# A change to a kernel

A Trainium2 kernel in Tile. Each change is traced through the code before it is run; then its result is given, and at the end why.

## The inputs

From the reference program:

~~~python
D_MODEL = 1024
BATCH = 1
SEQ = 512
DEPTH = 2
N_MIXERS = 2
HEAD_DIM = 64
ATTN_HEADS = D_MODEL // HEAD_DIM
ATTN_WIDTH = ATTN_HEADS * HEAD_DIM
DILATED_GROUPS = ((128, 1), (512, 4), (2048, 16))
N_GROUPS_A = len(DILATED_GROUPS)
ATTN_IN_COLS = 3 * N_GROUPS_A * ATTN_WIDTH + ATTN_WIDTH
REL_BUCKETS = 32
REL_MAX_DIST = 2048
SSM_WIDTH = D_MODEL
SSM_GROUP = 16
SSM_N_GROUPS = SSM_WIDTH // SSM_GROUP
SSM_STATE = 64
N_ATTN_LAYERS = (DEPTH + 1) // 2
N_SSM_LAYERS = DEPTH // 2
EPS = 1e-6
NEG = -1e30
DEPTH_2 = 4
N_MIXERS_2 = 3
N_A = (DEPTH_2 + 2) // N_MIXERS_2
N_B = (DEPTH_2 + 1) // N_MIXERS_2
N_C = DEPTH_2 // N_MIXERS_2
DA_HEADS = 8
DA_HEAD_DIM = 64
DA_QK = 2 * DA_HEADS * DA_HEAD_DIM
DA_V = DA_HEADS * 2 * DA_HEAD_DIM
HG_EXPAND = 128
HG_HEADS = D_MODEL // HG_EXPAND
HG_KDIM = HG_EXPAND
HG_VDIM = D_MODEL // HG_HEADS
HG_FDIM = HG_HEADS * HG_KDIM
HG_CHUNK = 64
SW_Q_HEADS = 16
SW_KV_HEADS = 2
SW_HEAD_DIM = 64
SW_GROUP = SW_Q_HEADS // SW_KV_HEADS
def setup_inputs(seed=0):
    out = dict(first_inputs(seed))
    for name, value in second_inputs(seed + 1).items():
        if name != "x":
            out[name + "_2"] = value
    return out
def setup_inputs(seed=0):
    import zlib
    import numpy as np
    out = dict(_drawn_inputs(seed))
    spreads = {}
    factors = {'ssm_a_re': 8.0,
     'ssm_b_glu': 8.0,
     'hg_lower_bound_2': 8.0,
     'da_subln_2': 8.0,
     'hg_gnorm_2': 8.0,
     'sw_sinks_2': 8.0}
    for name, (base, spread) in spreads.items():
        noise = np.random.default_rng([zlib.crc32(name.encode()), seed]).standard_normal(out[name].shape)
        drawn = base * np.exp(spread * noise) if base else spread * noise
        out[name] = jnp.asarray(drawn.astype(out[name].dtype))
    for name, factor in factors.items():
        out[name] = (out[name] * factor).astype(out[name].dtype)
    return out
~~~

## The kernel

This version passes the check below. Parts that the changes do not touch are left out, as marked.

~~~python
import math
from contextlib import ExitStack
from itertools import chain
import numpy as np
import concourse.bass as bass
import concourse.tile as tile
from concourse import mybir
from concourse._compat import with_exitstack
F32 = mybir.dt.float32
F32R = mybir.dt.float32r
ACTF = mybir.ActivationFunctionType
ALU = mybir.AluOpType
AX = mybir.AxisListType
P = 128
S = 512
D = 1024
TB = S // P
KT = D // P
ALPHA = 8.0 ** 0.25
BIG = 1e30
def run(steps):
    for _ in steps:
        pass
def together(active, n):
    for _ in range(n):
        for g in list(active):
            if next(g, active) is active:
                active.remove(g)
        yield
def weave(main, fill, n, of, after=0):
    i = j = 0
    for _ in main:
        i += 1
        while j < n and j * of < (i - after) * n:
            j += 1
            next(fill, None)
class Core:
    def __init__(self, ctx, tc):
        self.tc = tc
        nc = self.nc = tc.nc
        def pool(name, bufs, **k):
            return ctx.enter_context(tc.tile_pool(name=name, bufs=bufs, **k))
        PS = bass.MemoryType.PSUM
        self.const = pool("const", 1)
        self.wraw = pool("wraw", 2)
        self.whi = pool("whi", 3)
        self.wlo = pool("wlo", 3)
        self.t2p = pool("t2p", 8)
        self.gp = pool("gp", 16)
        self.pp = None
        self.sm = pool("sm", 4)
        self.dram = pool("dram", 1, space=bass.MemoryType.DRAM)
        self.ps_mm = pool("ps_mm", 3, space=PS)
        self.ps_sc = pool("ps_sc", 2, space=PS)
        self.ps_tr = pool("ps_tr", 2, space=PS)
        self.ps_av = pool("ps_av", 1, space=PS)
        self.n = 0
        ones = self.const.tile([P, P], F32, name="ones")
        self.ident = self.const.tile([P, P], F32, name="ident")
        nc.gpsimd.memset(ones, 1.0)
        nc.gpsimd.affine_select(out=self.ident, in_=ones, pattern=[[-1, P]], compare_op=ALU.is_equal,
                                fill=0.0, base=0, channel_multiplier=1)
        self.mhalf = self.const.tile([P, 4], F32, name="mhalf")
        nc.gpsimd.memset(self.mhalf, -0.5)
        self.xh = self.const.tile([P, KT, S], F32R, name="xh")
        self.xl = self.const.tile([P, KT, S], F32R, name="xl")
        self.h = None
        self.bg = None
        self.ticks = 0
        self.ahead = None
    def open_tables(self):
        self.side = ExitStack()
        self.tb = self.side.enter_context(self.tc.tile_pool(name="tb", bufs=1, side="right"))
    def close_tables(self):
        while self.bg is not None:
            self.tick()
        self.side.close()
        self.pp = self.side.enter_context(self.tc.tile_pool(name="pp", bufs=6, side="right"))
    def tb1(self, shape, name, bufs=1, tag=None):
        return self.tb.tile(shape, F32, tag=tag or name, name=self.nm(name), bufs=bufs)
    def tick(self):
        self.ticks += 1
        if self.bg is None or self.ticks <= 1:
# ... lines 84 to 86 left out
    def nm(self, s):
        self.n += 1
        return f"{s}_{self.n}"
    def g(self, shape, dt=F32, name="g", pool=None):
        return (pool or self.gp).tile(shape, dt, tag="g", name=self.nm(name))
    def t2(self, shape, dt=F32, name="t"):
        return self.t2p.tile(shape, dt, tag="t2", name=self.nm(name))
    def small(self, shape, name, bufs=None):
        return self.sm.tile(shape, F32, tag=name, name=self.nm(name), bufs=bufs)
    def psum(self, shape, pool, name="ps"):
        return pool.tile(shape, F32, tag="ps", name=self.nm(name))
    def bcast(self, vec, name="bc"):
        t = self.g([P, vec.shape[0]], name=name, pool=self.pp)
        self.nc.sync.dma_start(out=t, in_=vec.partition_broadcast(P))
        return t
    def split(self, src, hi, lo):
        self.nc.scalar.copy(hi, src)
        self.nc.vector.tensor_tensor(out=lo, in0=src, in1=hi.bitcast(F32), op=ALU.subtract)
    def chunk(self, pieces, kt, cols):
# ... lines 106 to 116 stand in the diff
        self.split(raw, hi, lo)
        return hi, lo
    def mm3(self, ps, a, b, start, stop):
        nc = self.nc
        nc.tensor.matmul(ps, lhsT=a[0], rhs=b[0], start=start, stop=False)
        nc.tensor.matmul(ps, lhsT=a[0], rhs=b[1], start=False, stop=False)
        nc.tensor.matmul(ps, lhsT=a[1], rhs=b[0], start=False, stop=stop)
    def xT(self, k, sl):
        return self.xh[:, k, sl], self.xl[:, k, sl]
    def projF(self, *a, **k):
        run(self.projF_steps(*a, **k))
    def projF_steps(self, pieces, cols, epi, X=None):
        X = X or self.xT
        wh, wl = self.chunk(pieces, KT, cols)
        for m in range(cols // P):
            ps = self.psum([P, S], self.ps_mm, "mm")
            ms = slice(m * P, m * P + P)
            for k in range(KT):
                self.mm3(ps, (wh[:, k, ms], wl[:, k, ms]), X(k, slice(0, S)), k == 0, k == KT - 1)
                if k == KT // 2 - 1:
                    yield
            epi(m, ps)
# ... lines 139 to 141 left out
    def projF_halves_steps(self, ws, epis):
        ch = [self.chunk(w if isinstance(w, list) else [w], KT, 256) for w in ws]
        pss = [[self.psum([P, S], pool, "mm") for m in range(2)] for pool in (self.ps_sc, self.ps_mm)]
        for hf in range(2):
            ts = slice(hf * 256, hf * 256 + 256)
            for c in range(2):
                for m in range(2):
                    ms = slice(m * P, m * P + P)
                    for k in range(KT):
                        self.mm3(pss[c][m][:, ts], (ch[c][0][:, k, ms], ch[c][1][:, k, ms]), self.xT(k, ts),
                                 k == 0, k == KT - 1)
# ... lines 153 to 155 left out
    def projT(self, *a):
        run(self.projT_steps(*a))
    def projT_steps(self, w, epi):
        toks = [slice(i * P, i * P + P) for i in range(TB)]
        wh, wl = self.chunk([w], KT, 256)
        for tp in range(2):
            ps = self.psum([P, 2, 256], self.ps_mm, "mm")
            for j in range(2):
                for k in range(KT):
                    self.mm3(ps[:, j, :], self.xT(k, toks[2 * tp + j]), (wh[:, k, :], wl[:, k, :]),
                             k == 0, k == KT - 1)
                if j == 0:
                    yield
            epi(tp, ps)
            yield
    def down(self, *a, **k):
        run(self.down_steps(*a, **k))
    def down_steps(self, X, w, epi):
        ch = [self.chunk([w[:, n * 512:n * 512 + 512]], 4, 512) for n in range(2)]
        for tb in range(TB):
            for n in range(2):
                ps = self.psum([P, 512], self.ps_mm, "mm")
                for k in range(4):
                    self.mm3(ps, X(k, slice(tb * P, tb * P + P)), (ch[n][0][:, k, :], ch[n][1][:, k, :]),
                             k == 0, k == 3)
                epi(tb, n, ps)
                yield
    def trans(self, out, in_):
        n = in_.shape[0]
        self.nc.tensor.transpose(out, in_, self.ident[:n, :n])
    def to_x(self, src, tb, qs=(0, 1)):
        for q in qs:
            ps = self.psum([P, 4, P], self.ps_tr, "tr")
            for j in range(4):
                k = q * 4 + j
                self.trans(ps[:, j, :], src[:, k * P:(k + 1) * P])
            sl = (slice(None), slice(q * 4, q * 4 + 4), slice(tb * P, tb * P + P))
            self.split(ps, self.xh[sl], self.xl[sl])
    def exp_ln_tables(self):
        self.tc.keep_in_program_order(self.nc.scalar.preload_act_table_set("natural_log_exp_and_others"))
    def sigmoid(self, out, x):
        A = self.nc.scalar.activation
        A(out=out, in_=x, func=ACTF.Exp, scale=-1.0)
        A(out=out, in_=out, func=ACTF.Ln, bias=1.0)
        A(out=out, in_=out, func=ACTF.Exp, scale=-1.0)
# ... lines 201 to 203 left out
    def rstd(self, out, var, eps):
        n = var.shape[1]
# ... lines 206 to 209 left out
        st = self.small([P, 2, 6], "bnst")
# ... lines 211 to 215 left out
    def mean_sq(self, x, out):
        junk = self.t2([P, 512], name="sq")
        self.nc.scalar.activation(out=junk, in_=x, func=ACTF.Square, scale=1.0 / 32, accum_out=out)
    def rms_rstd(self, x, ms=None):
        if ms is None:
            ms = self.small([P, 2], "ms")
            for c in range(2):
                self.mean_sq(x[:, c * 512:(c + 1) * 512], ms[:, c:c + 1])
        rs = self.small([P, 1], "rs")
        ve = self.small([P, 1], "ve1")
        self.nc.vector.tensor_scalar(out=ve, in0=ms[:, 0:1], scalar1=ms[:, 1:2], scalar2=1e-6, op0=ALU.add, op1=ALU.add)
        self.nc.gpsimd.tensor_tensor(out=rs, in0=ve, in1=self.mhalf[:, :1], op=ALU.pow)
        return rs
    def layer_norm(self, x, gb, bb):
        nc = self.nc
        mv = self.moments(x)
        rs = self.small([P, 1], "rs")
# ... lines 233 to 246 stand in the diff
        def epi(tb, n, ps):
            self.residual(tb, n, ps, False)
            if n == 1:
                self.layer_norm(self.h[tb], gb, bb)
# ... lines 251 to 296 stand in the diff
        nc.sync.dma_start(out=pt, in_=p.rearrange("(b p) c -> p b c", p=P))
        ph, pl = self.g([P, 2, S], F32R, "ph"), self.g([P, 2, S], F32R, "pl")
        for k in range(2):
            ps = self.psum([P, TB, P], self.ps_sc, "tr")
            for tb in range(TB):
                self.trans(ps[:, tb, :], pt[:, tb, k * P:k * P + P])
            self.split(ps.rearrange("p b t -> p (b t)"), ph[:, k, :], pl[:, k, :])
        return ph, pl
    def ple_product(self, ph, pl, w_ple):
        wh, wl = self.chunk([w_ple], 2, 1024)
        e = [self.g([P, D], name="ple") for _ in range(TB)]
        for tb in range(TB):
            ts = slice(tb * P, tb * P + P)
            for n in range(2):
                ns = slice(n * 512, n * 512 + 512)
                ps = self.psum([P, 512], self.ps_sc, "mm")
                for k in range(2):
                    self.mm3(ps, (ph[:, k, ts], pl[:, k, ts]), (wh[:, k, ns], wl[:, k, ns]), k == 0, k == 1)
                self.nc.scalar.copy(e[tb][:, ns], ps)
# ... lines 316 to 335 stand in the diff
        nc.gpsimd.memset(rb[32:33, :], 1.0)
        nc.scalar.dma_start(out=rb[0:32, :], in_=rel_bias)
        oh = self.g([33, L], name="oh")
        nc.scalar.dma_start(out=oh, in_=onehot)
        return rb, oh, L
    def bias_vectors(self, rb, oh, L):
        nc = self.nc
        v = self.g([16, L], name="bv")
        for c in range(0, L, 512):
            n = min(512, L - c)
            ps = self.psum([16, n], self.ps_av)
            nc.tensor.matmul(ps, lhsT=rb, rhs=oh[:, c:c + n], start=True, stop=True)
            nc.vector.tensor_copy(v[:, c:c + n], ps)
        d = self.dram.tile([32, 16, L], F32, name=self.nm("bvd"))
        nc.sync.dma_start(out=d.rearrange("r h l -> h r l"), in_=v[:, None, :].to_broadcast([16, 32, L]))
        return d
    def bias_tile(self, out, d, h0, nh, off, n):
        L = d.shape[2]
        src = d[0, h0:h0 + nh, 0:n]
        for a in range(0, P, 32):
            self.nc.sync.dma_start(out=out[a:a + 32], in_=bass.AP(tensor=src.tensor, offset=src.offset + off - a,
                                                                  ap=[[16 * L - 1, 32], [L, nh], [1, n]]))
    def pair_scores(self, products, bias, lo, nm, l, seed):
        nc = self.nc
        ps = self.psum([P, 2, 256], self.ps_sc, "sc")
        s = self.t2([P, 2, 256], name="s")
        for e in range(2):
            products(e, ps[:, e, :])
            nc.vector.tensor_tensor_reduce(out=s[:, e, lo:], in0=ps[:, e, :256 - lo], in1=bias[:, e, lo:], scale=1.0,
                                           scalar=seed[:, e:e + 1] if seed is not None else 3e38,
                                           op0=ALU.add, op1=ALU.min, accum_out=nm[:, e:e + 1])
            nc.scalar.activation(out=s[:, e, lo:], in_=s[:, e, lo:], func=ACTF.Exp, scale=-1.0,
                                 bias=nm[:, e:e + 1], accum_out=l[:, e:e + 1])
        return s
    def pair_turn(self, s, lo, copy):
        ps = self.psum([P, 2, 2, P], self.ps_tr, "tr")
        bs = range(lo // P, 2)
# ... lines 373 to 375 left out
        pt = self.t2([P, 2, 2, P], name="pt")
        copy(pt[:, :, lo // P:, :], ps[:, :, lo // P:, :])
        return pt
    def attend_pairs(self, n, scores, lo, values):
        s, pt = {}, {}
        for i in range(n + 2):
# ... lines 382 to 384 left out
            if 0 <= j < n:
                pt[j] = self.pair_turn(s.pop(j), lo(j), self.nc.vector.tensor_copy if j % 2 else self.nc.scalar.copy)
            j = i - 2
            if 0 <= j < n:
                values(j, pt.pop(j))
            yield
    def dilated(self, w_in, d1, g_out, rest):
# ... lines 392 to 400 left out
        def project_v(qd, g, t):
            t["v", g] = V = self.g([P, TB, 256], name="v")
            if g == 0:
                yield from self.projT_steps(col(2, 0, qd),
                                            lambda tp, ps: nc.scalar.copy(V[:, 2 * tp:2 * tp + 2, :], ps))
                return
            def epi(m, ps):
                vt = self.t2([P, 4, P], name="vt")
                nc.scalar.copy(vt, view(ps, g))
                def turn():
                    pv = self.psum([P, TB, P], self.ps_tr, "tr")
                    for r in range(4):
                        self.trans(pv[:, r, :], vt[:, r, :])
                    (nc.scalar.copy if m else nc.vector.tensor_copy)(V[:, :, m * P:m * P + P], pv)
                late.append(turn)
            yield from self.projF_steps([col(2, g, qd)], 256, epi)
        def with_late(steps):
            while True:
                n = len(late)
                if next(steps, steps) is steps:
# ... lines 421 to 423 left out
                del late[:n]
                yield
        def project_q(qd, g, t):
            t["q", g] = Q = [self.g([P, 2, S], name="q") for _ in range(2)]
# ... lines 428 to 430 left out
            def epi(m, ps):
                for e in range(2):
                    r = slice(64 * e, 64 * e + 64)
                    nc.scalar.mul(dst(Q[m][r], e, g), view(ps[r], g), -0.125)
            yield from self.projF_steps([col(0, g, qd)], 256, epi)
        def project_k(qd, g, t):
            t["k", g] = K = self.g([P, 2, S], name="k")
            yield from self.projF_steps([col(1, g, qd)], 256,
                                        lambda m, ps: nc.vector.tensor_copy(dst(K, m, g), view(ps, g)))
        def project_z(qd, t):
            t["z"] = zs = self.g([P, 2, S], name="zs")
# ... lines 442 to 446 left out
        def attend(qd, g, t):
# ... lines 448 to 453 left out
            def scores(i):
                u, m = divmod(i, 2)
                us, hs = slice(u * P, u * P + P), slice(2 * m, 2 * m + 2)
                def products(e, ps):
                    if g == 0:
                        k0 = max(0, u - 1) * P
                        nc.tensor.matmul(ps[:, :u * P + P - k0], lhsT=t["q", 0][m][:, e, us],
                                         rhs=t["k", 0][:, m, k0:u * P + P], start=True, stop=True)
                        return
                    for i in range(2):
                        nc.tensor.matmul(ps[:, i * P:i * P + P], lhsT=t["q", 1 + i][m][:, e, us],
                                         rhs=t["k", 1 + i][:, m, us], start=True, stop=True)
                return self.pair_scores(products, b[:, hs, :], lo(i), st[:, u, 0, hs], st[:, u, 1, hs], None)
            def lo(i):
                return P if g == 0 and i < 2 else 0
            def V(i, e, k):
                u, m = divmod(i, 2)
                c = slice((2 * m + e) * 64, (2 * m + e) * 64 + 64)
                return t["v", 0][:, u - 1 + k, c] if g == 0 else t["v", 1 + k][:, u, c]
            def values(i, pt):
                u, m = divmod(i, 2)
                po = self.psum([P, P], self.ps_av, "av")
                for e in range(2):
                    for k in range(lo(i) // P, 2):
                        nc.tensor.matmul(po[:, 64 * e:64 * e + 64], lhsT=pt[:, e, k, :], rhs=V(i, e, k),
                                         start=(k == lo(i) // P), stop=(k == 1))
                (nc.vector.tensor_copy if m else nc.scalar.copy)(O[:, u, m * P:m * P + P], po)
            for i, _ in enumerate(self.attend_pairs(8, scores, lo, values)):
# ... lines 482 to 484 left out
        def merge(qd, t):
            st0, st1, O0, O1, zs = t["st", 0], t["st", 1], t["O", 0], t["O", 1], t["z"]
            hi, lo = self.g([P, 2, S], F32R, "gh"), self.g([P, 2, S], F32R, "gl")
            g_out.append((hi, lo))
            sides = (st0, st1, O0), (st1, st0, O1)
            x8s = []
            for i, (st, other, O) in enumerate(sides):
                ps = self.psum([8, 4, P], self.ps_av, "x8")
                for u in range(TB):
                    self.trans(ps[:, u, :], other[:, u, :, :].rearrange("p a h -> p (a h)"))
                x8 = self.t2([8, S], name="x8")
# ... lines 496 to 500 left out
                x8s.append(x8)
                yield
            for x8, (st, other, O) in zip(x8s, sides):
                po = self.psum([P, TB, 2, 4], self.ps_av, "xo")
# ... lines 505 to 509 left out
                nc.vector.tensor_tensor(out=e[:, 0], in0=mn, in1=st[:, :, 0, :], op=ALU.subtract)
                nc.vector.tensor_tensor(out=e[:, 1], in0=mn, in1=po[:, :, 0, :], op=ALU.subtract)
                nc.scalar.activation(out=e, in_=e, func=ACTF.Exp)
# ... lines 513 to 523 left out
            for m in range(2):
                ms = slice(m * P, m * P + P)
                p0 = self.psum([P, TB, P], self.ps_tr, "tr")
                p1 = self.psum([P, TB, P], self.ps_tr, "tr")
# ... lines 528 to 531 left out
                t = self.t2([P, S])
# ... lines 533 to 536 left out
                self.split(t, hi[:, m, :], lo[:, m, :])
# ... lines 538 to 542 left out
        for qd in range(4):
            nxt = {}
# ... lines 545 to 547 left out
            for n in "qkv":
                del now[n, 0]
# ... lines 550 to 562 left out
    def mixer_a(self, x, pre_g, post_g, w_in, w_out, bias, next_g, spill=None, next_w=None):
        nc = self.nc
        bias = self.bias_operands(*bias)
        gb = self.load_h(x, nc.sync, pre_g)
        for tb in range(TB):
# ... lines 568 to 572 left out
        G = []
# ... lines 574 to 579 left out
        for tb in range(TB):
# ... lines 581 to 584 left out
    def out_proj_rms(self, G, w, post_g, x, next_g, spill=None, next_w=None):
# ... lines 586 to 588 left out
        for st in range(2):
            if st == 1:
                gb = self.bcast(post_g)
                nb = self.bcast(next_g) if next_g is not None else None
                self.load_h(x, nc.gpsimd, pool=self.pp if nb is None else None)
            def epi(tb, n, ps):
                sl = slice(n * 512, n * 512 + 512)
                if st == 0:
                    nc.scalar.copy(y[tb][:, sl], ps)
                    return
                nc.vector.tensor_tensor(out=y[tb][:, sl], in0=y[tb][:, sl], in1=ps, op=ALU.add)
                if n == 0:
                    ms[tb] = self.small([P, 2], "ms")
                self.mean_sq(y[tb][:, sl], ms[tb][:, n:n + 1])
                if n == 0:
                    return
                rs = self.rms_rstd(y[tb], ms[tb])
                h = self.h[tb]
                nc.vector.scalar_tensor_tensor(out=y[tb], in0=y[tb], scalar=rs, in1=gb, op0=ALU.mult, op1=ALU.mult)
                nc.vector.tensor_tensor(out=h, in0=h, in1=y[tb], op=ALU.add)
                if nb is None:
                    self.to_x(h, tb)
                    return
                if spill is not None:
                    nc.gpsimd.dma_start(out=spill[tb * P:tb * P + P], in_=h)
                rs = self.rms_rstd(h)
                nc.vector.scalar_tensor_tensor(out=y[tb], in0=h, scalar=rs, in1=nb, op0=ALU.mult, op1=ALU.mult)
                self.to_x(y[tb], tb)
# ... lines 617 to 622 left out
    def diff_attention(self, w_in, lam, subln, d2, lam_init, g_out, rest):
# ... lines 624 to 635 left out
        sub = self.small([P, 128], "sub", 1)
        nc.gpsimd.dma_start(out=sub, in_=subln.partition_broadcast(P))
        nc.vector.tensor_scalar(out=sub, in0=sub, scalar1=1.0 - lam_init, scalar2=None, op0=ALU.mult)
        def project(qd, out):
            cs = lambda i, n: w_in[:, i * 1024 + qd * 256 + n.start:i * 1024 + qd * 256 + n.stop]
# ... lines 641 to 643 left out
            for m in range(2):
# ... lines 645 to 647 left out
                epi = lambda i, ps: (self.pack_k(ps, kh, kl) if i else self.pack_q(ps, q))
# ... lines 649 to 651 left out
        def scores(bt, Q, Kh, Kl, V, u, m):
            nk = u * P + P
            nm, l = self.small([P, 2], "nm"), self.small([P, 2], "l")
# ... lines 655 to 690 left out
        def attend(qd, qkv):
            late, ots = {}, {}
            for i in range(8 + 3):
# ... lines 694 to 704 left out
                if i >= 4 and i % 2 == 0:
                    m, w = divmod(i // 2 - 2, 2)
                    ts = slice(256 * w, 256 * w + 256)
# ... lines 708 to 711 left out
        ps = self.psum([P, 2, P], self.ps_tr, "tr")
# ... lines 713 to 731 left out
        self.nc.tensor.matmul(ps, lhsT=q, rhs=kh[:, ks], start=True, stop=False)
        self.nc.tensor.matmul(ps, lhsT=q, rhs=kl[:, ks], start=False, stop=True)
    def heads_by_quarters(self, project, attend, rest, n, period, tail, after):
        qkv, active = [], []
        run(project(0, qkv))
        for qd in range(4):
            nxt = []
# ... lines 739 to 746 left out
    def swa(self, w_in, sinks, d2, g_out, rest):
        nc = self.nc
        ns = self.small([P, 16], "ns", 1)
        nc.gpsimd.dma_start(out=ns, in_=sinks.partition_broadcast(P))
        nc.vector.tensor_scalar(out=ns, in0=ns, scalar1=-1.0, scalar2=None, op0=ALU.mult)
        V = self.g([P, TB, P], name="v")
# ... lines 753 to 760 left out
        k0, k1 = w_in[:, 1024:1088], w_in[:, 1088:1152]
# ... lines 762 to 773 left out
        def attend(qd, bq):
# ... lines 775 to 777 left out
            def scores(i):
# ... lines 779 to 782 left out
                nm, l, es = (self.small([P, 2], n) for n in ("nm", "l", "es"))
# ... lines 784 to 795 left out
            def lo(i):
                return P if i < 2 else 0
            def values(i, pt):
# ... lines 799 to 806 left out
                if m == 1:
                    us = slice(u * P, u * P + P)
# ... lines 809 to 819 left out
        ps = self.psum([P, 4, 8], self.ps_av, "lb")
# ... lines 821 to 837 left out
    def hgrn(self, w_in, gnorm, lower, masks, g_out, rest):
# ... lines 839 to 848 left out
        def project(qd, out):
            cs = lambda i: w_in[:, i * 1024 + qd * 256:i * 1024 + qd * 256 + 256]
            q, k, G, V = (self.g([P, 2, S], name=n) for n in "qkGv")
            sg = self.g([P, 2, S], name="sg", pool=self.pp)
# ... lines 853 to 871 left out
        def attend(qd, t):
            q, k, G, V, sg = t
# ... lines 874 to 881 left out
    def hgrn_head(self, q, k, G, V, sg, gn, mk, out_h, out_l):
# ... lines 883 to 886 left out
        def prepare(i):
            h = 64 >> i
            U = self.t2([P, S], name="U")
# ... lines 890 to 908 left out
        U = prepare(0)
        ps = self.psum([P, TB, P], self.ps_sc, "lv")
        for u in range(TB):
            us = slice(u * P, u * P + P)
# ... lines 913 to 915 left out
        for i in range(1, 7):
            U, last = prepare(i), U
# ... lines 918 to 962 left out
        ps = self.psum([P, TB, P], self.ps_tr, "tr")
# ... lines 964 to 973 left out
        V = self.nc.vector
        V.tensor_tensor(out=outr, in0=ar, in1=br, op=ALU.mult)
        V.tensor_tensor(out=t, in0=ai, in1=bi, op=ALU.mult)
        V.tensor_tensor(out=outr, in0=outr, in1=t, op=ALU.subtract)
        V.tensor_tensor(out=outi, in0=ar, in1=bi, op=ALU.mult)
        V.tensor_tensor(out=t, in0=ai, in1=br, op=ALU.mult)
        V.tensor_tensor(out=outi, in0=outi, in1=t, op=ALU.add)
    def s5_tables(self, T, a_re, a_im, log_dt, b_re, b_im, c_re, c_im, d_skip):
        nc = self.nc
        V = nc.vector
        NG, NA, W = 64, 9, 7
        T.update({n: self.dram.tile(s, F32, name="s5" + n) for n, s in (
# ... lines 986 to 988 left out
        are, aim, dt, x = sc("are"), sc("aim"), sc("dt"), sc("ax")
# ... lines 990 to 993 left out
        V.tensor_scalar(out=nsgn, in0=sgn, scalar1=-1.0, scalar2=None, op0=ALU.mult)
        for src, dst in ((a_re, are), (a_im, aim)):
# ... lines 996 to 1003 left out
        V.tensor_tensor(out=x, in0=are, in1=dt, op=ALU.mult)
# ... lines 1005 to 1011 left out
        cs = [1 / 6227020800, -1 / 39916800, 1 / 362880, -1 / 5040, 1 / 120, -1 / 6]
# ... lines 1013 to 1051 left out
        V.tensor_tensor(out=den, in0=are, in1=are, op=ALU.mult)
        V.tensor_tensor(out=t1, in0=aim, in1=aim, op=ALU.mult)
        V.tensor_tensor(out=den, in0=den, in1=t1, op=ALU.add)
        V.reciprocal(out=den, in_=den)
        V.tensor_tensor(out=fr, in0=PI[:, 1, :], in1=aim, op=ALU.mult)
        V.scalar_tensor_tensor(out=t1, in0=PR[:, 1, :], scalar=-1.0, in1=are, op0=ALU.add, op1=ALU.mult)
        V.tensor_tensor(out=fr, in0=fr, in1=t1, op=ALU.add)
        V.tensor_tensor(out=fr, in0=fr, in1=den, op=ALU.mult)
        V.tensor_tensor(out=fi, in0=PI[:, 1, :], in1=are, op=ALU.mult)
        V.scalar_tensor_tensor(out=t1, in0=PR[:, 1, :], scalar=-1.0, in1=aim, op0=ALU.add, op1=ALU.mult)
        V.tensor_tensor(out=fi, in0=fi, in1=t1, op=ALU.subtract)
        V.tensor_tensor(out=fi, in0=fi, in1=den, op=ALU.mult)
        V.tensor_scalar(out=fi, in0=fi, scalar1=sgn, scalar2=None, op0=ALU.mult)
        eye = sc("eye", 32)
        V.tensor_reduce(out=eye, in_=self.ident.rearrange("p (j c) -> p c j", c=32), axis=AX.X, op=ALU.add)
# ... lines 1067 to 1073 left out
        def load(ft):
            gs = slice(8 * ft, 8 * ft + 8)
            b, cn = self.tb1([P, 8, 16], "b", 2), self.tb1([P, P], "cn", 2)
            for i, src in enumerate((b_re, b_im)):
                nc.sync.dma_start(out=b[64 * i:64 * i + 64], in_=src[gs].rearrange("g p c -> p g c"))
            for i, src in enumerate((c_re, c_im)):
                nc.sync.dma_start(out=cn[:, 64 * i:64 * i + 64], in_=src[gs].rearrange("g c p -> (g c) p"))
            return b, cn
        def prepare(ft, b, cn):
            bx = self.tb1([P, 3, 8, 16], "bx")
            bs, bb, bbs = (bx[:, i] for i in range(3))
            cx = self.tb1([P, 2, P], "cx")
            ps = self.psum([P, P], self.ps_av, "cT")
# ... lines 1087 to 1091 left out
            V.tensor_tensor(out=bb, in0=b, in1=bc(fr), op=ALU.mult)
            V.tensor_tensor(out=bs, in0=bs, in1=bc(fi), op=ALU.mult)
            V.tensor_tensor(out=bb, in0=bb, in1=bs, op=ALU.add)
            self.swap_halves(bbs, bb)
            V.tensor_scalar(out=bbs, in0=bbs, scalar1=sgn, scalar2=None, op0=ALU.mult)
            cg, cw = (cx[:, i].rearrange("p (g c) -> p g c", c=16) for i in range(2))
            return cg, cw, bb, bbs, bx
        def pair(ft, hf, cg, cw, bb, bbs):
            hs = slice(2 * hf, 2 * hf + 2)
            ws = slice(8 * ft + 2 * hf, 8 * ft + 2 * hf + 2)
            co, ck, t = (self.tb1([P, 2, 8, 16], "w", W) for _ in range(3))
            a, w = outer(cg[:, hs, :], PR[:, 1:9, ws])
            V.tensor_tensor(out=co, in0=a, in1=w, op=ALU.mult)
            a, w = outer(cw[:, hs, :], PI[:, 1:9, ws])
            V.tensor_tensor(out=t, in0=a, in1=w, op=ALU.mult)
            V.tensor_tensor(out=co, in0=co, in1=t, op=ALU.subtract)
            cp = t.rearrange("p g t c -> p g (t c)").rearrange("p g (c t) -> p g c t", t=8)
            nc.gpsimd.tensor_copy(cp.rearrange("p g c t -> p g t c"), co)
            nc.sync.dma_start(out=T["mo"][ft][:, hs, :], in_=cp.rearrange("p g c t -> p g (c t)"))
            V.tensor_copy(ck[:, :, 0, :], cg[:, hs, :])
            V.tensor_copy(ck[:, :, 1:8, :], co[:, :, 0:7, :])
            bt, t = (self.tb1([P, 2, 8, 16], "w", W) for _ in range(2))
            a, w = outer(bb[:, hs, :], PR[:, 0:8, ws])
            V.tensor_tensor(out=bt, in0=a, in1=w, op=ALU.mult)
            a, w = outer(bbs[:, hs, :], PI[:, 0:8, ws])
# ... lines 1117 to 1119 left out
        def turned(ft, hf, bt):
            ps = self.psum([P, 2, P], self.ps_tr, "tr")
# ... lines 1122 to 1125 left out
            nc.sync.dma_start(out=T["mi"][ft][:, 2 * hf:2 * hf + 2, :].rearrange("(c t) g x -> t c (g x)", t=8),
                              in_=mi.rearrange("p g x -> p (g x)"))
        def within(ft, qd, bx, cks):
            ps = self.psum([P, P], self.ps_av, "kt")
# ... lines 1130 to 1139 left out
            for g in range(4):
                src = kp[32 * g:32 * g + 16, 0:P]
                nc.sync.dma_start(out=T["w"][ft][:, 4 * qd + g, :].rearrange("(c i) x -> c i x", c=16),
                                  in_=bass.AP(tensor=src.tensor, offset=src.offset,
                                              ap=[src.ap[0], [16, 8], src.ap[1]]))
        def rotations(ft, hf):
            ws = slice(8 * ft + 4 * hf, 8 * ft + 4 * hf + 4)
            ct, st, t = (self.tb1([P, 4, 64], "w", W) for _ in range(3))
            V.memset(ct[:, :, 0:1], 1.0)
            V.memset(st[:, :, 0:1], 0.0)
            for j in range(6):
                n = 1 << j
                ab = [v[:, 3 + j, ws].rearrange("p (g o) -> p g o", o=1).to_broadcast([P, 4, n]) for v in (AC, AS)]
# ... lines 1153 to 1155 left out
            for n, v in (("ct", ct), ("st", st)):
                nc.sync.dma_start(out=T[n][ft][:, 256 * hf:256 * hf + 256], in_=v.rearrange("p g k -> p (g k)"))
        loaded = load(0)
        yield
        for ft in range(8):
            cg, cw, bb, bbs, bx = prepare(ft, *loaded)
            if ft < 7:
                loaded = load(ft + 1)
            cks = []
            for hf in range(4):
                ck, bt = pair(ft, hf, cg, cw, bb, bbs)
                cks.append(ck)
# ... lines 1168 to 1174 left out
    def s5(self, w_in, w_glu, b_glu, T):
        nc = self.nc
        V = nc.vector
# ... lines 1178 to 1184 left out
        def load_a(ft):
            mi, cs = self.g([P, 8, P], name="mi"), self.g([P, 2, 8, 64], name="cs")
            nc.sync.dma_start(out=mi, in_=T["mi"][ft])
            for i, n in enumerate(("ct", "st")):
                nc.sync.dma_start(out=fl(cs[:, i]), in_=T[n][ft])
            par_a[ft] = mi, cs[:, 0], cs[:, 1]
        def load_b(ft):
            w, mo = (self.g([P, 8, P], name=n, pool=self.pp) for n in ("w", "mo"))
            nc.sync.dma_start(out=w, in_=T["w"][ft])
            nc.sync.dma_start(out=mo, in_=T["mo"][ft])
            par_b[ft] = w, mo
        def turn_w(ft):
            w, mo = par_b[ft]
            wt = self.g([P, 8, 16, 8], name="wt", pool=self.pp)
            nc.gpsimd.tensor_copy(wt.rearrange("p g c s -> p g s c"), w.rearrange("p g (s c) -> p g s c", c=16))
            par_b[ft] = wt.rearrange("p g c s -> p g (c s)"), mo
        def store_u(ft, ps):
            us = self.t2([P, 8, 64], name="us")
            nc.scalar.copy(us[:, ::-1, :], ps.rearrange("p (k s) -> p s k", s=8))
            nc.scalar.dma_start(out=ud[ft], in_=us)
# ... lines 1205 to 1209 left out
        def states(ft):
            mi, ct, st = par_a.pop(ft)
            u, f = uf[ft][:, 0], uf[ft][:, 1]
            rt = self.t2([P, 8, 64], name="rt")
            nc.gpsimd.tensor_copy(rt, T["r8"][:, 8 * ft:8 * ft + 8].rearrange("p (g o) -> p g o", o=1)
                                  .to_broadcast([P, 8, 64]))
            nc.gpsimd.memset(rt[:, :, 0:1], 0.0)
            pf = self.psum([P, 8, 64], self.ps_sc, "f")
            for g in range(8):
                nc.tensor.matmul(pf[:, g, :], lhsT=mi[:, g, :], rhs=u[:, g, :], start=True, stop=True)
            fs = self.t2([P, 8, 64], name="fs")
# ... lines 1221 to 1225 left out
            fs = self.t2([P, 8, 64], name="fs")
# ... lines 1227 to 1229 left out
            V.tensor_tensor(out=f, in0=f, in1=fs, op=ALU.subtract)
        def outputs(ft):
            w, mo = par_b.pop(ft)
            t = uf.pop(ft)
            py = self.psum([P, 8, 64], self.ps_sc, "y")
# ... lines 1235 to 1237 left out
            ys = self.t2([P, 8, 64], name="ys")
            nc.scalar.copy(ys, py)
            nc.scalar.dma_start(out=by_chunk(yd[ft]), in_=ys)
            yts[ft] = yt = self.t2([P, 8, 64], name="yt")
            nc.sync.dma_start(out=yt, in_=yd[ft])
        def gelu(ft):
            if ft % 2 == 0:
                G[ft // 2] = self.g([P, 2, S], F32R, "gh"), self.g([P, 2, S], F32R, "gl")
            yt = fl(yts.pop(ft))
            nc.scalar.activation(out=yt, in_=yt, func=ACTF.Gelu_apprx_tanh)
            self.split(yt, *(t[:, ft % 2, :] for t in G[ft // 2]))
        def gate(z, ps):
            if z % 2 == 0:
                zs[z // 2] = self.g([P, 2, S], name="zs")
            nc.scalar.activation(out=zs[z // 2][:, z % 2, :].rearrange("p (s k) -> p s k", k=64),
                                 in_=ps.rearrange("p (k s) -> p s k", s=8), func=ACTF.Silu)
        tiles = 0, 1, 8, 9, 2, 3, 4, 5, 6, 7, 10, 11, 12, 13, 14, 15
# ... lines 1255 to 1262 left out
        def slot(n, ps):
            if tiles[n] < 8:
                store_u(tiles[n], ps)
            else:
                gate(tiles[n] - 8, ps)
            stage_work(n)
        wc = [w_in[:, c * P:c * P + 256] for c in tiles[::2]]
        first = self.projF_halves_steps(wc[:2], [lambda m, ps: slot(m, ps), lambda m, ps: slot(2 + m, ps)])
        next(first)
        stage_work(-1)
        run(first)
        for c in range(2, 8):
            self.projF([wc[c]], 256, lambda m, ps: slot(2 * c + m, ps))
        def glu(ft, ps):
            sg = self.t2([P, S], name="sg")
            nc.scalar.activation(out=sg, in_=ps, func=ACTF.Sigmoid, bias=bg[:, ft:ft + 1])
            y = self.t2([P, S], name="y")
            gh, gl = (t[:, ft % 2, :].bitcast(F32) for t in G[ft // 2])
            V.tensor_tensor(out=y, in0=gh, in1=gl, op=ALU.add)
            V.tensor_tensor(out=y, in0=y, in1=sg, op=ALU.mult)
            V.tensor_tensor(out=sg.rearrange("p (k s) -> p s k", s=8), in0=y.rearrange("p (s k) -> p s k", k=64),
                            in1=zs[ft // 2][:, ft % 2, :].rearrange("p (s k) -> p s k", k=64), op=ALU.mult)
# ... lines 1285 to 1290 stand in the diff
        h = 64 >> i
        for s in range(128):
            if s % (2 * h) < h:
                b = s // (2 * h)
                out[s, i, b * h:b * h + h] = 1
    return out
def buckets(dist, max_dist):
    n = np.maximum(dist, 1).astype(np.float32)
    large = 16 + (np.log(n / np.float32(16)) / np.float32(math.log(max_dist / 16)) * np.float32(16)).astype(np.int32)
    return np.where(dist < 16, np.maximum(dist, 0), np.minimum(large, 31))
# ... lines 1301 to 1321 left out
def blocks(ctx: ExitStack, tc: tile.TileContext, a: dict, out: bass.AP):
# ... lines 1323 to 1326 left out
    T = {}
    c.bg = c.s5_tables(T, *[a["ssm_" + n][0] for n in (
        "a_re", "a_im", "log_dt", "b_re", "b_im", "c_re", "c_im", "d")])
    x1 = c.dram.tile([S, D], F32, name="x1")
    c.mixer_a(a["x"][0], a["attn_pre_norm"][0], a["attn_post_norm"][0], a["attn_w_in"][0], a["attn_w_out"][0],
              (a["rel_bias"], a["oh1"], 896), a["ssm_pre_norm"][0], x1, a["ssm_w_in"][0][:, 0:256])
    c.s5(a["ssm_w_in"][0], a["ssm_w_glu"][0], a["ssm_b_glu"][0], T)
    d2 = c.bias_vectors(*c.bias_operands(a["rel_bias_2"], a["oh2"], 1024))
    run(c.out_proj_rms(c.xT, a["ssm_w_out"][0], a["ssm_post_norm"][0], x1, None))
    for i in range(4):
        G = c.pairs()
        j = i // 3
        kind = ("da", "hg", "sw")[i % 3]
        rest = c.out_proj(c.of_pairs(G), a[f"{kind}_w_out_2"][j], a["ln_g_2"][i, 0], a["ln_b_2"][i, 0])
        if i % 3 == 0:
            c.diff_attention(a["da_w_in_2"][j], a["da_lambda_2"][j], a["da_subln_2"][j], d2,
                             0.8 - 0.6 * math.exp(-0.3 * i), G, rest)
        elif i % 3 == 1:
            c.hgrn(a["hg_w_in_2"][j], a["hg_gnorm_2"][j], a["hg_lower_bound_2"], a["lmask"], G, rest)
# ... lines 1346 to 1353 stand in the diff
        "ssm_b_glu", "ssm_w_out", "ssm_post_norm", "p_2", "rel_bias_2", "hg_lower_bound_2", "da_w_in_2",
        "da_lambda_2", "da_subln_2", "da_w_out_2", "hg_w_in_2", "hg_gnorm_2", "hg_w_out_2", "sw_w_in_2",
        "sw_sinks_2", "sw_w_out_2", "ln_g_2", "ln_b_2", "w_up_2", "w_down_2", "w_ple_2", "w_ple_gate_2"]
def kernel(**inputs):
    import concourse.bacc as _bacc
    from concourse.bass_utils import run_bass_kernel_spmd as _run
    nc = _bacc.Bacc("TRN2", target_bir_lowering=False, num_devices=1)
    arrays, aps = {}, {}
    for name, a in [(n, inputs[n]) for n in _INS] + list(constants().items()):
        a = np.ascontiguousarray(a)
        arrays[f"in_{name}_dram"] = a
        aps[name] = nc.dram_tensor(f"in_{name}_dram", a.shape, mybir.dt.from_np(a.dtype), kind="ExternalInput").ap()
    out = nc.dram_tensor("out_0_dram", (1, S, D), F32, kind="ExternalOutput").ap()
# ... lines 1367 to 1370 left out
~~~

## The check

Each version is built for the chip and then run in the instruction-level simulator with its race detector on. The run must end, and the outputs must be finite and agree with the reference within bounds. A version can fail by a data race, a semaphore race, a deadlock, NaN or inf, wrong values, a read of memory that it has not written, or a refusal by the build. The simulator fills memory that was never written with NaN and refuses most reads of bytes that still belong to an earlier tile. Tile gives a tile its slot at its first write; tiles of one tag take their slots in the order in which the code first writes them, while other ready work may be reordered; a deadlock over slots is found when the kernel is built. The race detector takes semaphore waits and drains, with what follows from them, as order. Queue order serves between TensorE's matmuls and transposes, except in the row-tile case below; on another engine it does not order a compute instruction's write after an earlier compute instruction's read, whatever the distance. It also counts as data races, when nothing orders them, two engines on one PSUM bank and 32-partition quadrant, reads included; two matmuls from different row tiles of one tiling mode into one bank and quadrant; and two Pool instructions in which different Q7 cores both read or both write the same 16 partitions, the cores being counted from each operand's start partition. A wait on an engine's compute instruction covers its earlier compute instructions. Most reads of SBUF or PSUM bytes last written under another tensor's name are refused, padding included.

## Change 1, to the kernel above

~~~diff
--- before.py
+++ after.py
@@ -106,11 +106,13 @@
         if self.ahead is not None:
             ready, self.ahead = self.ahead, None
             return ready
+        return self.chunk_of([w.rearrange("(k p) c -> p k c", p=P) for w in pieces], kt, cols)
+    def chunk_of(self, pieces, kt, cols):
         raw = self.wraw.tile([P, kt, cols], F32, tag="w", name=self.nm("wr"))
         c = 0
         for w in pieces:
-            n = w.shape[1]
-            self.nc.sync.dma_start(out=raw[:, :, c:c + n], in_=w.rearrange("(k p) c -> p k c", p=P))
+            n = w.shape[2]
+            self.nc.sync.dma_start(out=raw[:, :, c:c + n], in_=w)
             c += n
         hi = self.whi.tile([P, kt, cols], F32R, tag="w", name=self.nm("wh"))
         lo = self.wlo.tile([P, kt, cols], F32R, tag="w", name=self.nm("wl"))
@@ -233,14 +235,12 @@
         self.rstd(rs, mv[:, 1:2], 1e-5)
         nc.vector.scalar_tensor_tensor(out=x, in0=x, scalar=mv[:, 0:1], in1=gb, op0=ALU.subtract, op1=ALU.mult)
         nc.vector.scalar_tensor_tensor(out=x, in0=x, scalar=rs, in1=bb, op0=ALU.mult, op1=ALU.add)
-    def residual(self, tb, n, ps, first):
-        sl = slice(n * 512, n * 512 + 512)
-        h = self.h[tb]
+    def residual(self, tb, n, ps, first, sign=ALU.add):
+        h = self.h[tb][:, n * 512:n * 512 + 512]
         if first:
-            self.nc.vector.scalar_tensor_tensor(out=h[:, sl], in0=h[:, sl], scalar=ALPHA, in1=ps,
-                                                op0=ALU.mult, op1=ALU.add)
+            self.nc.vector.scalar_tensor_tensor(out=h, in0=h, scalar=ALPHA, in1=ps, op0=ALU.mult, op1=sign)
         else:
-            self.nc.vector.tensor_tensor(out=h[:, sl], in0=h[:, sl], in1=ps, op=ALU.add)
+            self.nc.vector.tensor_tensor(out=h, in0=h, in1=ps, op=sign)
     def out_proj(self, G, w, ln_g, ln_b):
         yield from self.down_steps(G, w[0:512], lambda tb, n, ps: self.residual(tb, n, ps, True))
         gb, bb = self.bcast(ln_g, "lng"), self.bcast(ln_b, "lnb")
@@ -251,46 +251,82 @@
                 self.to_x(self.h[tb], tb)
         yield from self.down_steps(lambda k, ts: G(4 + k, ts), w[512:], epi)
     def ffn(self, w_up, w_down, ln_g, ln_b, p, w_ple):
-        nc = self.nc
         us = {}
-        def up(st):
+        def up(st, between=None):
             us[st] = []
             def epi(m, ps):
                 if m == 0:
-                    us[st].append((self.g([P, 2, S], F32R, "uh"), self.g([P, 2, S], F32R, "ul")))
+                    us[st].append(self.g([P, 2, S], name="u"))
                 r = self.t2([P, S])
-                nc.scalar.activation(out=r, in_=ps, func=ACTF.Relu)
-                u = self.t2([P, S])
-                nc.vector.tensor_tensor(out=u, in0=r, in1=r, op=ALU.mult)
-                self.split(u, us[st][-1][0][:, m, :], us[st][-1][1][:, m, :])
+                self.nc.scalar.activation(out=r, in_=ps, func=ACTF.Relu)
+                self.nc.scalar.activation(out=us[st][-1][:, m, :], in_=r, func=ACTF.Square)
             ws = [w_up[:, st * 512 + c * 256:st * 512 + c * 256 + 256] for c in range(2)]
             if st == 0:
                 self.projF_halves(ws, [epi, epi])
             else:
-                for w in ws:
+                for c, w in enumerate(ws):
                     self.projF([w], 256, epi)
-        def down(st, done=None):
-            def epi(tb, n, ps):
-                self.residual(tb, n, ps, st == 0)
-                if done and n == 1:
-                    done(tb)
-            self.down(lambda k, ts: (us[st][k // 2][0][:, k % 2, ts], us[st][k // 2][1][:, k % 2, ts]),
-                      w_down[st * 512:st * 512 + 512], epi)
-            del us[st]
-        up(0)
-        for st in range(1, 8):
-            up(st)
-            down(st - 1)
-        pp = self.ple_prepare(p)
-        gb, bb = self.bcast(ln_g, "lng"), self.bcast(ln_b, "lnb")
+                    if c == 0 and between is not None:
+                        between()
         def done(tb):
             self.layer_norm(self.h[tb], gb, bb)
-            if tb:
-                self.to_x(self.h[tb - 1], tb - 1)
-        down(7, done)
-        e = self.ple_product(*pp, w_ple)
-        self.to_x(self.h[3], 3)
-        return e
+            self.to_x(self.h[tb], tb)
+        for j in range(4):
+            b = DownWeights(self, w_down[j * 1024:j * 1024 + 1024])
+            up(2 * j)
+            up(2 * j + 1, b.begin)
+            if j == 3:
+                pp = self.ple_prepare(p)
+                gb, bb = self.bcast(ln_g, "lng"), self.bcast(ln_b, "lnb")
+            self.down_block(us.pop(2 * j), us.pop(2 * j + 1), b, j == 0, done if j == 3 else None)
+        return self.ple_product(*pp, w_ple), lambda: [done(tb) for tb in (2, 3)]
+    def down_block(self, k1, k2, b, first, done):
+        nc = self.nc
+        V = nc.vector
+        T = [slice(0, 256), slice(256, 512)]
+        def part(k, t):
+            return [x[:, :, T[t]] for x in k]
+        def mix(out, f):
+            for i in range(2):
+                f(out[i], i)
+            return out
+        def operand(src):
+            hi, lo = self.g([P, 4, 256], F32R, "ah"), self.g([P, 4, 256], F32R, "al")
+            for i in range(2):
+                self.split(src[i], hi[:, 2 * i:2 * i + 2, :], lo[:, 2 * i:2 * i + 2, :])
+            return hi, lo
+        touched = set()
+        def add(tb, n, ps, sign=ALU.add):
+            self.residual(tb, n, ps, first and (tb, n) not in touched, sign)
+            touched.add((tb, n))
+        def product(a, w, pool, to, after=None):
+            for i in range(2):
+                ps = self.psum([P, 512], pool, "mm")
+                for k in range(4):
+                    x = tuple(t[:, k, i * P:i * P + P] for t in a)
+                    self.mm3(ps, x, (w[0][:, k, :], w[1][:, k, :]), k == 0, k == 3)
+                for r, n, sign in to:
+                    add(2 * r + i, n, ps, sign)
+                if after:
+                    after(i)
+        sub = ALU.subtract
+        a11, a12, a21, a22 = part(k1, 0), part(k2, 0), part(k1, 1), part(k2, 1)
+        t = self.g([P, 4, 256], name="s")
+        s1 = mix([t[:, 0:2, :], t[:, 2:4, :]],
+                 lambda o, i: V.tensor_tensor(out=o, in0=a22[i], in1=a21[i], op=sub))
+        even, odd, plus = self.ps_sc, self.ps_mm, ALU.add
+        product(operand(a11), b.take("11"), even, [(0, 0, plus), (0, 1, sub), (1, 0, plus), (1, 1, sub)])
+        s3 = mix(a21, lambda o, i: V.tensor_tensor(out=o, in0=a11[i], in1=a21[i], op=sub))
+        s2 = mix(a11, lambda o, i: V.scalar_tensor_tensor(out=o, in0=s3[i], scalar=-1.0, in1=a22[i],
+                                                          op0=ALU.mult, op1=sub))
+        product(operand(a12), b.take("21"), odd, [(0, 0, plus)])
+        s4 = mix(a12, lambda o, i: V.scalar_tensor_tensor(out=o, in0=a12[i], scalar=-1.0, in1=s2[i],
+                                                          op0=ALU.mult, op1=sub))
+        product(operand(s1), b.take("11+12"), even, [(0, 1, sub), (1, 1, sub)])
+        product(operand(s4), b.take("22"), odd, [(0, 1, sub)])
+        product(operand(s2), b.take("11+12+22"), even, [(0, 1, sub), (1, 0, plus), (1, 1, sub)], done)
+        product(operand(s3), b.take("22+12"), odd, [(1, 1, sub), (1, 0, plus)])
+        product(operand(a22), b.take("11+12+22+21"), odd, [(1, 0, plus)])
     def ple_prepare(self, p):
         nc = self.nc
         pt = self.g([P, TB, 256], name="p")
@@ -316,20 +352,24 @@
         return e
     def ple(self, e, w_gate, last, out=None):
         nc = self.nc
-        for c in range(4):
-            cs = slice(c * 256, c * 256 + 256)
-            def epi(tp, ps):
-                for j in range(2):
-                    tb = 2 * tp + j
-                    sg = self.t2([P, 256])
-                    nc.scalar.activation(out=sg, in_=ps[:, j, :], func=ACTF.Sigmoid)
-                    nc.vector.tensor_tensor(out=sg, in0=sg, in1=e[tb][:, cs], op=ALU.mult)
-                    nc.vector.tensor_tensor(out=self.h[tb][:, cs], in0=self.h[tb][:, cs], in1=sg, op=ALU.add)
-                    if last:
-                        nc.sync.dma_start(out=out[tb * P:tb * P + P, cs], in_=self.h[tb][:, cs])
-                    elif c == 3:
-                        self.to_x(self.h[tb], tb)
-            self.projT(w_gate[:, cs], epi)
+        for n in range(2):
+            ns = slice(n * 512, n * 512 + 512)
+            ch = [self.chunk([w_gate[r * 512:r * 512 + 512, ns]], 4, 512) for r in range(2)]
+            for tb in range(TB):
+                ps = self.psum([P, 512], self.ps_mm, "mm")
+                for k in range(KT):
+                    hi, lo = ch[k // 4]
+                    self.mm3(ps, self.xT(k, slice(tb * P, tb * P + P)), (hi[:, k % 4, :], lo[:, k % 4, :]),
+                             k == 0, k == KT - 1)
+                sg = self.t2([P, 512])
+                h = self.h[tb][:, ns]
+                nc.scalar.activation(out=sg, in_=ps, func=ACTF.Sigmoid)
+                nc.vector.tensor_tensor(out=sg, in0=sg, in1=e[tb][:, ns], op=ALU.mult)
+                nc.vector.tensor_tensor(out=h, in0=h, in1=sg, op=ALU.add)
+                if last:
+                    nc.sync.dma_start(out=out[tb * P:tb * P + P, ns], in_=h)
+                elif n == 1:
+                    self.to_x(self.h[tb], tb)
     def bias_operands(self, rel_bias, onehot, L):
         nc = self.nc
         rb = self.small([33, 16], "rb", 1)
@@ -1285,6 +1325,37 @@
             self.split(sg, self.xh[:, ft, :], self.xl[:, ft, :])
         for c in range(4):
             self.projF([w_glu[:, c * 256:c * 256 + 256]], 256, lambda m, ps: glu(2 * c + m, ps), X=self.of_pairs(G))
+class DownWeights:
+    def __init__(self, core, w):
+        self.core = core
+        self.part = {f"{r + 1}{c + 1}": w[r * 512:r * 512 + 512, c * 512:c * 512 + 512].rearrange("(k p) c -> p k c", p=P)
+                     for r in range(2) for c in range(2)}
+        self.raw = {"11": self.load("11"), "22": self.load("22")}
+        self.split = {}
+    def load(self, name):
+        tiles = [self.core.g([P, 2, 512], name="wq") for _ in range(2)]
+        for i, t in enumerate(tiles):
+            self.core.nc.sync.dma_start(out=t, in_=self.part[name][:, 2 * i:2 * i + 2, :])
+        return tiles
+    def begin(self):
+        self.split["11"] = self.take("11")
+    def take(self, name):
+        if name in self.split:
+            return self.split.pop(name)
+        c = self.core
+        if name == "21":
+            return c.chunk_of([self.part["21"]], 4, 512)
+        hi = c.whi.tile([P, 4, 512], F32R, tag="w", name=c.nm("wh"))
+        lo = c.wlo.tile([P, 4, 512], F32R, tag="w", name=c.nm("wl"))
+        tiles = self.raw.pop(name)
+        for i, t in enumerate(tiles):
+            c.split(t, hi[:, 2 * i:2 * i + 2, :], lo[:, 2 * i:2 * i + 2, :])
+        nxt = {"11": "12", "11+12": "22", "11+12+22": "21", "22": "12"}.get(name)
+        if nxt:
+            for i, t in enumerate(tiles):
+                c.nc.gpsimd.dma_start(out=t, in_=self.part[nxt][:, 2 * i:2 * i + 2, :], accum_op=ALU.add)
+            self.raw[name + "+" + nxt] = tiles
+        return hi, lo
 def level_masks():
     out = np.zeros((128, 7, 64), np.float32)
     for i in range(7):
@@ -1346,8 +1417,9 @@
         else:
             c.swa(a["sw_w_in_2"][j], a["sw_sinks_2"][j], d2, G, rest)
         run(rest)
-        e = c.ffn(a["w_up_2"][i], a["w_down_2"][i], a["ln_g_2"][i, 1], a["ln_b_2"][i, 1],
-                  a["p_2"][i, 0], a["w_ple_2"][i])
+        e, norms = c.ffn(a["w_up_2"][i], a["w_down_2"][i], a["ln_g_2"][i, 1], a["ln_b_2"][i, 1],
+                         a["p_2"][i, 0], a["w_ple_2"][i])
+        norms()
         c.ple(e, a["w_ple_gate_2"][i], i == 3, out[0])
 _INS = ["x", "rel_bias", "attn_pre_norm", "attn_w_in", "attn_w_out", "attn_post_norm", "ssm_pre_norm", "ssm_w_in",
         "ssm_a_re", "ssm_a_im", "ssm_log_dt", "ssm_b_re", "ssm_b_im", "ssm_c_re", "ssm_c_im", "ssm_d", "ssm_w_glu",
~~~

### Trace

1. Hunks in order.
 - `chunk` now rearranges its pieces and calls `chunk_of` (tags `w` in wraw, whi and wlo).
 - `residual` gains `sign`.
 - `ffn` stores one F32 `u` per pair instead of hi/lo, and `down_block` forms seven products from 2x2 blocks (gp slots, ps_sc and ps_mm banks, h).
 - `ple` uses 512-column chunks of half the contraction.
 - `DownWeights` loads two weight blocks and adds others by `gpsimd.dma_start(..., accum_op=ALU.add)`.
 - `blocks` unpacks `e, norms` and calls `norms()` before `ple`.

2. `chunk_of` takes `n = w.shape[2]`. A piece [1024, 256] becomes [128, 8, 256], so n=256 fills `raw[:, :, 0:256]`, the same bytes as before. `take("21")` passes a block already shaped [128, 4, 512]. The `ahead` hand-over stays in `chunk`, so `chunk_of` cannot consume it. No raw tile is larger than 2048 fp32 = 8 KiB, so no pool slot grows.

3. Does the seven-product form give the product? By `part`, a11 and a12 are tokens 0:256 of k1 and k2, and a21 and a22 are tokens 256:512. The code gives s1 = a22-a21, s3 = a11-a21, s2 = -s3-a22 = a21-a11-a22, s4 = -a12-s2 = -a12-a21+a11+a22.
 - C11 = a11·B11 + a12·B21. Right.
 - C12 = -P1-P3-P4-P5. B11: -a11-(a22-a21)-(a21-a11-a22) = 0. B12: -(a22-a21)-(a21-a11-a22) = a11. B22: -s4-s2 = a12. Right.
 - C21 = P1+P5+P6+P7. B11: a11+s2+a22 = a21. B12 and B22: s2+s3+a22 = 0. B21: a22. Right.
 - C22 = -P1-P3-P5-P6. B11: -a11-s1-s2 = 0. B12: -s1-s2-s3 = a21. B22: -s2-s3 = a22. Right.

4. Are in-place blocks overwritten too early? s1 reads a21 into the separate tile `t` before s3 replaces a21. `operand(a11)` copies a11 before s2 replaces it, and s3 reads a11 before that too. `operand(a12)` precedes s4. a22 is never overwritten. The write of s2 into a11 follows reads by ACT and DVE; Tile tracks both and inserts the semaphores.

5. The first-touch rule. The P1 list names (0,0), (0,1), (1,0), (1,1) for i=0 and 1, so tb = 2r+i covers 0..3 with both n. At j=0 each of the eight halves is scaled by ALPHA once, with `h*ALPHA ± ps`; `touched` then forces plain add or subtract. At j=1..3 `first` is False. Each DVE instruction has one PSUM input, `ps`, within what the Trainium skill's PSUM page allows for VectorE.

6. Contraction indices. `us[st]` has two [P,2,S] tiles, one per 256-column chunk, so feature 128·(2c+m) is operand plane k=2c+m. `operand` puts src[i] at `2*i:2*i+2`, and the weight block is arranged `(k p) c -> p k c`, the same order. The stationary slice is `i*P:i*P+P` for token block 2r+i. The last plane, k=3, is c=1, m=1 against rows 384:512.

7. Weight names. `begin` takes "11", stores the pair in `split`, and starts the add of 12 under "11+12". Then "11" pops the split and "21" is loaded fresh. "11+12" is split and 22 added; "22" is split and 12 added, key "22+12". "11+12+22" is split and 21 added; "22+12" has no next; "11+12+22+21" has none. All seven requests hit a key.

8. Are the accumulating DMAs ordered? The Trainium skill's DMA page warns that an accumulate reads its destination and loses other writes landing in between, and that queue order is no protection. Here each accumulate rewrites `t` after `c.split(t, ...)`, whose ACT and DVE reads must finish first (WAR), and those reads waited for the earlier load or add. The next accumulate into that tile waits in turn on the next split. The other two tiles are separate. Issuing from gpsimd is the required SWDGE path; source and destination are both fp32, in 2 KiB runs. The destination has been filled by `load`, so no NaN enters. Closed by the split between every two adds.

9. gp slots, 16. Within a j: raw 4, u 4, `t` 1, two products' operands 4: 13. At j=3, pt, ph and pl make 16. Can allocation order lock? A third operand waits for P1's matmuls, which need only weights already split and a ps_sc bank, at j=3 freed by the splits in `ple_prepare`. The next j's `wq` loads wait on earlier readers alone. After the block, four `e` tiles follow with ph and pl live, easily within 16. h was loaded with `pool=self.pp if nb is None`, so four of pp's six slots hold h and `gb`, `bb` take the other two; the older lng and lnb were last read in `run(rest)`. No gp tile waits for something written only later.

10. whi and wlo, 3 each. In up(2j+1) the order is c0, "11", c1, then "21", "11+12", and so on. "11" is held across c1, but two slots suffice for c0 and c1, and "21" takes the slot c0 gives back. `ple` holds two chunks, then the next n takes the third and then a freed one after n=0's tb=3. Those matmuls do not depend on the later chunk, so there is no cycle.

11. PSUM. `product` uses ps_sc (2 banks) or ps_mm (3), each tile [P,512] fp32 = one bank. One group of 12 matmuls with start at k=0 and stop at k=3 fills it, then up to four DVE reads follow. The next use of the slot waits for release. `up` at j=0 holds two banks of each pool, as `projF_halves_steps` prints, and releases them before `down_block`.

12. Are norms early? `done` runs in P5 after its adds for i. For tb 0 and 1 the C11 terms (P1, P2) and the C12 terms (P1, P3, P4, P5) have been added. P6 and P7 touch r=1 only, tb 2 and 3, normed by `norms()` after. `to_x` replaces xh columns tb; all `up` calls reading xh precede `down_block` at j=3, so tracked reads come first. `norms` still finds gb and bb under their own tiles.

13. `ple`: ch[k // 4] holds rows 512r, with k % 4 inside. `sg` [P,512] is 2 KiB, the same as other t2 tiles. At n=1 `to_x(self.h[tb], tb)` overwrites columns that only this tb reads, whose matmuls at n=0 and n=1 are already issued; the sigmoid waited on the group. The output store covers both column halves for all tb.

14. Rounding: the fp32 weight sums are again split hi/lo and multiplied by `mm3`, and P1's cancellation costs a few fp32 units in h before the norm. Relu followed by Square on ScalarE is the same function as before; the skill lists both at a 1-ULP budget. No large gain in error follows, though the exact bounds are not shown.

15. Weighing: algebra, names and ordering hold. The riskiest new access is the accumulate into `t`, closed by `c.split(t, ...)` before it and by Tile's tracking after it. Slot pressure at j=3 is the next risk, closed by the count in step 9. The forecast is a pass, with residual doubt on unseen lines and numeric bounds.

Verdict before the run: it passes the check (chance of passing: 85 in 100).

### Result

The version passed the check. It also gave the right result on a Trainium2 chip.

## Why change 1 passed

A near version deadlocked:

~~~text
DeadlockException: Deadlock detected!
Tile wq_2106_11610 (needed by I-11612, InstDMACopy from kernel.py::1340) is waiting for a slot of tag 'g' of pool 'pp' (bufs=6); all of that tag's slots are held by h_1447_8709, h_1448_8710, h_1449_8711, h_1450_8712, wq_2104_11606, wq_2105_11607.
Tile wr_2201_12394 (needed by I-12395, InstDMACopy from kernel.py::115) is waiting for a slot of tag 'w' of pool 'wraw' (bufs=2); all of that tag's slots are held by wr_2185_12268, wr_2193_12331.
If the tiles on a line above must be live at the same time, raise bufs= for their tag or give some of them another tag.
  line 1441, in kernel: with tile.TileContext(nc) as tc:
~~~

From that version to this one:

~~~diff
--- before.py
+++ after.py
@@ -287,9 +287,8 @@
         def part(k, t):
             return [x[:, :, T[t]] for x in k]
-        def mix(f):
-            t = self.g([P, 4, 256], name="s")
+        def mix(out, f):
             for i in range(2):
-                f(t[:, 2 * i:2 * i + 2, :], i)
-            return [t[:, 0:2, :], t[:, 2:4, :]]
+                f(out[i], i)
+            return out
         def operand(src):
             hi, lo = self.g([P, 4, 256], F32R, "ah"), self.g([P, 4, 256], F32R, "al")
@@ -301,33 +300,32 @@
             self.residual(tb, n, ps, first and (tb, n) not in touched, sign)
             touched.add((tb, n))
-        def product(a, w, ps, more, epi):
+        def product(a, w, pool, to, after=None):
             for i in range(2):
+                ps = self.psum([P, 512], pool, "mm")
                 for k in range(4):
                     x = tuple(t[:, k, i * P:i * P + P] for t in a)
-                    self.mm3(ps[i], x, (w[0][:, k, :], w[1][:, k, :]), k == 0 and not more, k == 3)
-                epi(i, ps[i])
-        banks = lambda pool: [self.psum([P, 512], pool, "mm") for _ in range(2)]
+                    self.mm3(ps, x, (w[0][:, k, :], w[1][:, k, :]), k == 0, k == 3)
+                for r, n, sign in to:
+                    add(2 * r + i, n, ps, sign)
+                if after:
+                    after(i)
         sub = ALU.subtract
         a11, a12, a21, a22 = part(k1, 0), part(k2, 0), part(k1, 1), part(k2, 1)
-        s1 = mix(lambda t, i: V.tensor_tensor(out=t, in0=a22[i], in1=a21[i], op=sub))
-        s3 = mix(lambda t, i: V.tensor_tensor(out=t, in0=a11[i], in1=a21[i], op=sub))
-        X = banks(self.ps_sc)
-        product(operand(a11), b.take("11"), X, False, lambda i, ps: add(i, 0, ps))
-        s2 = mix(lambda t, i: V.scalar_tensor_tensor(out=t, in0=s3[i], scalar=-1.0, in1=a22[i], op0=ALU.mult, op1=sub))
-        product(operand(a12), b.take("21"), banks(self.ps_mm), False, lambda i, ps: add(i, 0, ps))
-        s4 = mix(lambda t, i: V.scalar_tensor_tensor(out=t, in0=a12[i], scalar=-1.0, in1=s2[i], op0=ALU.mult, op1=sub))
-        Y = banks(self.ps_mm)
-        product(operand(s1), b.take("11+12"), Y, False, lambda i, ps: add(2 + i, 1, ps, sub))
-        product(operand(s4), b.take("22"), Y, True, lambda i, ps: add(i, 1, ps, sub))
-        def u2(i, ps):
-            add(i, 1, ps, sub)
-            add(2 + i, 0, ps)
-            add(2 + i, 1, ps, sub)
-            if done:
-                done(i)
-        product(operand(s2), b.take("11+12+22"), X, True, u2)
-        Z = banks(self.ps_mm)
-        product(operand(s3), b.take("22+12"), Z, False, lambda i, ps: add(2 + i, 1, ps, sub))
-        product(operand(a22), b.take("11+12+22+21"), Z, True, lambda i, ps: add(2 + i, 0, ps))
+        t = self.g([P, 4, 256], name="s")
+        s1 = mix([t[:, 0:2, :], t[:, 2:4, :]],
+                 lambda o, i: V.tensor_tensor(out=o, in0=a22[i], in1=a21[i], op=sub))
+        even, odd, plus = self.ps_sc, self.ps_mm, ALU.add
+        product(operand(a11), b.take("11"), even, [(0, 0, plus), (0, 1, sub), (1, 0, plus), (1, 1, sub)])
+        s3 = mix(a21, lambda o, i: V.tensor_tensor(out=o, in0=a11[i], in1=a21[i], op=sub))
+        s2 = mix(a11, lambda o, i: V.scalar_tensor_tensor(out=o, in0=s3[i], scalar=-1.0, in1=a22[i],
+                                                          op0=ALU.mult, op1=sub))
+        product(operand(a12), b.take("21"), odd, [(0, 0, plus)])
+        s4 = mix(a12, lambda o, i: V.scalar_tensor_tensor(out=o, in0=a12[i], scalar=-1.0, in1=s2[i],
+                                                          op0=ALU.mult, op1=sub))
+        product(operand(s1), b.take("11+12"), even, [(0, 1, sub), (1, 1, sub)])
+        product(operand(s4), b.take("22"), odd, [(0, 1, sub)])
+        product(operand(s2), b.take("11+12+22"), even, [(0, 1, sub), (1, 0, plus), (1, 1, sub)], done)
+        product(operand(s3), b.take("22+12"), odd, [(1, 1, sub), (1, 0, plus)])
+        product(operand(a22), b.take("11+12+22+21"), odd, [(1, 0, plus)])
     def ple_prepare(self, p):
         nc = self.nc
@@ -1336,5 +1334,5 @@
         self.split = {}
     def load(self, name):
-        tiles = [self.core.g([P, 2, 512], name="wq", pool=self.core.pp) for _ in range(2)]
+        tiles = [self.core.g([P, 2, 512], name="wq") for _ in range(2)]
         for i, t in enumerate(tiles):
             self.core.nc.sync.dma_start(out=t, in_=self.part[name][:, 2 * i:2 * i + 2, :])
~~~

The easiest place to break was the home of the four weight tiles. `DownWeights.__init__` loads "11" and "22" at once, two `wq` tiles each. The "11" tiles gather 12, 22 and 21 and are last read by `b.take("11+12+22+21")`, after `b.take("22")`.

The near version put them in `pp`: `self.core.g([P, 2, 512], name="wq", pool=self.core.pp)`. The message names the six holders: four `h` and wq_2104, wq_2105, the pair for "11". wq_2106, first of "22", waits. Eight tiles must live in six slots. By the code, the "11" pair ends only in the seventh product, while "22" is needed in the fourth, so waiting frees nothing. The `wraw` line is likely a consequence.

Here `self.core.g([P, 2, 512], name="wq")` takes `gp`, with 16 slots: four `wq`, four `u`, one `t`, two per product's operand, and `pt`, `ph`, `pl` at the end. Two operands in flight make 16. The in-place `mix` replaces four separate `s` tiles by one `t`; whether four would also have locked `gp` is not run. The deciding rule, from message and code, is that tiles live together must not outnumber their tag's slots.

The trace in hindsight. The forecast was right. Step 9 decided it: it counted 13 `gp` slots, 16 with `pt`, `ph` and `pl`, and found four of `pp`'s six slots held by `h`. The near message confirms those four `h` tiles. Step 7's order of the seven requests supplies the lifetime of the "11" tiles.

Step 9 rested on the left-out body of `load_h`, step 11 on the left-out end of `projF_halves_steps`, and step 14 on a guess about the error bounds. The pass settles the bounds and slots for this run; the right result on the chip supports the values there.

To carry over. When new long-lived tiles go into a shared pool tag, add the tiles already resident there and follow each new tile to its last reader. If all of the tag's slots are held by tiles whose last readers must themselves come after the work of a tile still waiting for a slot, the build deadlocks.
